# A change to a kernel

A Trainium2 kernel in raw Bass. Each change is traced through the code before it is run; then its result is given, and at the end why.

## The inputs

From the reference program:

~~~python
D_MODEL = 1024
BATCH = 1
SEQ = 256
DEPTH = 2
GRID_W = 64
CTX_LEN = 256
N_FOURIER_GROUPS = 4
FOURIER_GROUP_DIM = D_MODEL // 8
FOURIER_WIDTH = N_FOURIER_GROUPS * FOURIER_GROUP_DIM
N_SGU_HEADS = 4
SGU_HEAD_DIM = D_MODEL // 8
SGU_WIDTH = N_SGU_HEADS * SGU_HEAD_DIM
CHUNK = 128
EVEN_IN_WIDTH = FOURIER_WIDTH + 2 * SGU_WIDTH
EVEN_OUT_WIDTH = FOURIER_WIDTH + SGU_WIDTH
NA_HEADS = 16
NA_HEAD_DIM = D_MODEL // NA_HEADS
WIN_H = 8
WIN_W = 16
D_FF = 2816
CONV_W = 3
N_MOD = 6
EPS = 1e-6
NEG_INF = -1e30
N_EVEN = (DEPTH + 1) // 2
N_ODD = DEPTH // 2
DEPTH_2 = 1
HEAD_DIM = 64
DIL_GROUPS = ((128, 1), (512, 4), (2048, 16))
DIL_HEADS = 4
DIL_WIDTH = len(DIL_GROUPS) * DIL_HEADS * HEAD_DIM
DIL_OUT = DIL_HEADS * HEAD_DIM
SWA_Q_HEADS = 16
SWA_KV_HEADS = 2
SWA_REP = SWA_Q_HEADS // SWA_KV_HEADS
SWA_WINDOW = 128
SWA_Q_WIDTH = SWA_Q_HEADS * HEAD_DIM
SWA_KV_WIDTH = SWA_KV_HEADS * HEAD_DIM
N_ALIBI_HEADS = SWA_Q_HEADS + len(DIL_GROUPS) * DIL_HEADS
TOP_K = 4
def setup_inputs(seed=0):
    out = dict(first_inputs(seed))
    for name, value in second_inputs(seed + 1).items():
        if name != "x":
            out[name + "_2"] = value
    return out
def setup_inputs(seed=0):
    import zlib
    import numpy as np
    out = dict(_drawn_inputs(seed))
    spreads = {}
    factors = {'odd_q_g': 8.0,
     'odd_k_g': 6.639,
     'odd_rpb': 8.0,
     'ffn_conv_b': 4.31,
     'sinks_2': 4.992,
     'router_b_2': 2.901,
     'b_gate_2': 8.0,
     'b_up_2': 8.0,
     'b_down_2': 6.484,
     'ln2_b_2': 2.842}
    for name, (base, spread) in spreads.items():
        noise = np.random.default_rng([zlib.crc32(name.encode()), seed]).standard_normal(out[name].shape)
        drawn = base * np.exp(spread * noise) if base else spread * noise
        out[name] = __import__('jax').numpy.asarray(drawn.astype(out[name].dtype))
    for name, factor in factors.items():
        out[name] = (out[name] * factor).astype(out[name].dtype)
    return out
~~~

## The kernel

This version passes the check below. Parts that the changes do not touch are left out, as marked.

~~~python
from contextlib import ExitStack
import numpy as np
import concourse.bass as bass
from concourse import mybir
F32 = mybir.dt.float32
F32R = mybir.dt.float32r
I32 = mybir.dt.int32
U32 = mybir.dt.uint32
ALU = mybir.AluOpType
ACT = mybir.ActivationFunctionType
AX = mybir.AxisListType.X
ADD, MULT, SUB, MAX, MIN = ALU.add, ALU.mult, ALU.subtract, ALU.max, ALU.min
P = 128
D = 1024
KC = D // P
L = 256
FF = 2816
FC = FF // P
NE = 32
CAP = 64
NOV = 4 * L // CAP
SLOT = 4096
# ... lines 23 to 32 left out
NB = 560
# ... lines 34 to 38 left out
def build(nc, a, out):
    def sb(name, shape, dt=F32):
        return nc.alloc_sbuf_tensor(name, shape, dt)
    def over(name, shape, base):
        return nc.alloc_sbuf_tensor_at(name, shape, F32R, offset=base)
# ... lines 44 to 57 left out
    xT = sb("xT", [P, KC, 512])
# ... lines 59 to 61 left out
    big = sb("big", [P, 12288])
# ... lines 63 to 69 left out
    xs_ = [over("x_hi", [P, KC, L], b_h), over("x_lo", [P, KC, L], b_h + 4 * KC * L)]
# ... lines 71 to 76 left out
    bc = sb("bc", [P, NB])
    ones = sb("ones", [P, P])
    onesd = sb("onesd", [P, P])
    epsc = sb("epsc", [P, 2])
    at_ = nc.alloc_sbuf_tensor_at("at", [P, 6, 512], F32, offset=b_wk)
# ... lines 82 to 85 left out
    part = [sb(f"part{i}", [P, 512]) for i in range(2)]
    zz = sb("zz", [P, 1024])
    nrm = sb("nrm", [P, 12])
    zb = [zz[:, 512 * i:512 * i + 512] for i in range(2)]
    bias_ = over("bias", [P, 1024], b_wk)
# ... lines 91 to 99 left out
    wkf = nc.alloc_sbuf_tensor_at("wk_flat", [P, 2080], F32, offset=b_wk + 4 * 1024)
# ... lines 101 to 106 left out
    def sem(name):
        return ctx.enter_context(nc.semaphore(name))
# ... lines 109 to 126 left out
    s_xlo, s_mlo = sem("s_x_lo"), sem("s_merged_lo")
# ... lines 128 to 135 left out
    s_dist, s_rw = sem("s_dist"), sem("s_rw")
    s_dbias, s_wbias, s_sink = sem("s_dilated_bias"), sem("s_window_bias"), sem("s_sink")
    s_sig = sem("s_gates_sigmoid")
    s_stat, s_lroot = sem("s_ln_stats"), sem("s_ln_root")
    s_rwsum, s_g8, s_diag = sem("s_router_sums"), sem("s_gain_cols"), sem("s_diagonals")
    s_rused = sem("s_residual_used")
    s_late = [sem("s_bgate0"), sem("s_bgate1"), sem("s_bup0"), sem("s_bup1")]
    s_late2 = [sem("s_bdown"), sem("s_ln2g"), sem("s_ln2b")]
    s_bhi, s_blo, s_sel4 = sem("s_bias_hi"), sem("s_bias_lo"), sem("s_sel4")
    s_gate, s_gneg, s_gexp = sem("s_router"), sem("s_router_neg"), sem("s_router_exp")
    s_w = [sem(f"s_expert{i}") for i in range(7)]
    s_wused = [sem(f"s_expert_used{i}") for i in range(7)]
    s_sel = sem("s_chosen")
    s_E = sem("s_pair_rows")
    s_h, s_sigm = sem("s_moe_hidden"), sem("s_moe_sigmoid")
    s_scat = sem("s_scattered")
    s_led = sem("s_ledger")
    s_ovi, s_ovs = sem("s_overflow_list"), sem("s_overflow_sel")
# ... lines 154 to 160 stand in the diff
        up = a["ffn_w_up"][l].rearrange("(k p) n -> p k n", p=P)
        down = a["ffn_w_down"][l].rearrange("(k p) n -> p k n", p=P)
        return ([[((0, KC, 256), up[:, :, 256 * i:256 * i + 256]),
                  ((2048, KC, 256), up[:, :, FF + 256 * i:FF + 256 * i + 256])] for i in range(FC // 2)] +
                [[((0, 11, 256), down[:, 11 * n:11 * n + 11, 256 * i:256 * i + 256])]
                 for i in range(4) for n in range(2)])
    w2 = a["w_in_2"]
    W = [cols_of(a["even_w_in"], 512 * i, 512) for i in range(3)]
    W += [cols_of(a["even_w_out"], 512 * i, 512) for i in range(2)]
    W_UP = [len(W)]
    W += ffn_tiles(0)
    W_QKV = len(W)
    W += [cols_of(a["odd_w_qkv"], 512 * i, 512) for i in range(6)]
    W_Z = len(W)
    W += [[((0, 16, ZW), a["zwin"][n].rearrange("p (h m) -> p h m", h=16))] for n in range(2)]
    W_O = len(W)
    W += [cols_of(a["odd_w_o"], 512 * i, 512) for i in range(2)]
# ... lines 178 to 187 left out
    W_PB = len(W)
# ... lines 189 to 193 left out
    cum = [sum(npc[:t]) for t in range(NW + 1)]
    landed = [16 * sum(len(W[u]) for u in range(t % 3, t + 1, 3)) for t in range(NW)]
    hpl = [sum(u not in RAWS for u in range(t)) % 2 for t in range(NW)]
# ... lines 197 to 199 left out
    def wpair(t, i=0):
        off, x, y = W[t][i][0]
        return tuple(view(wr, SLOT * s + off, x, y) for s in (SL_B + hpl[t], t % 3))
# ... lines 203 to 205 left out
    MPLACE = [SL_B, SL_C, SL_B + 1, 2] + [SL_C] * 20
# ... lines 207 to 213 left out
    def take(e, name, hold=False, bank=None, by=None):
        b = bank
        while b is None:
# ... lines 217 to 224 left out
        fulls[b] += by is None
# ... lines 226 to 229 left out
    def emptied(name):
        b, n = full[name]
        return s_free[b], n
    def bank(name):
        return ps[full[name][0]]
# ... lines 235 to 238 left out
    def half(pair_, *idx):
        return tuple(v[idx] for v in pair_)
    def hpart(k, lo, hi):
        return tuple(v[:, k, lo:hi] for v in hs_)
# ... lines 243 to 247 left out
    hz0 = [sum(KC * (NT[i] // L) for i in range(q)) for q in range(5)]
    dg0 = [sum(NT[i] // P for i in range(q)) for q in range(5)]
    sqacc = [(zb[1] if q == 2 else wk[3][:, 0:512])[:, 0:NT[q]] for q in range(4)]
    rdg = wk[2][:, 0:512]
    fT, uT, vN, Bc = view(big, 0, 4, 512), view(big, 2048, 4, 512), view(big, 4096, 4, 512), view(big, 6144, 16, 256)
    dft = big[:, 10240:11520]
    dftc, cl, sl = dft[:, 0:256], view(dft, 256, 2, L), view(dft, 768, 2, L)
    wsT = view(big, 11520, 4, P)
    gT = view(big, 0, FC, 512)
    qT, kT, vv = view(big, 0, KC, L), view(big, 2048, KC, 512), view(big, 6144, 4, D)
    bm = [hT[:, i, :] for i in range(4)]
    gq8 = sm[0][:, 0:1]
    rw = view(big, 12032, KC, NE)
    aq, ak, bq, bk = view(big, 0, 6, L), view(big, 1536, 6, L), view(big, 3072, 8, L), view(big, 5120, 2, L)
    av, bv = view(big, 5632, 2, 768), view(big, 7168, 2, P)
    sg = [view(big, 7936 + 2048 * i, KC, L) for i in range(2)]
    dist, dist_b = view(ring, SLOT * SL_C, 2, 3, L), view(ring, SLOT * SL_C + 6 * L, 256)
    dbias = [xT[:, 2 * i:2 * i + 2, L:512] for i in range(4)]
    wbias = [view(ring, SLOT * SL_C + 2560 + 256 * i, 256) for i in range(4)]
    ROWS = ((0, P + 1), (P + 1, 2 * P + 1))
    yN, bdn = view(big, 0, 2, D), big[0:NE, 2048:3072]
# ... lines 269 to 277 stand in the diff
    lg, oh, gk = view(big, 5376, 2, NE), view(big, 5440, 8, NE), view(big, 5696, 8, NE)
    Mt, G, pos = view(big, 5952, 2, NE), view(big, 6016, 2, NE), view(big, 6080, 2, NE)
    GT = big[0:NE, 6144:6400]
    top, i4, ex4 = view(big, 6400, 2, 20), view(big, 6440, 2, 4), view(big, 6448, 2, 4)
    ov = big[:, 6480:7040]
    ovE, ovB = ov[:, 144:160], ov[:, 160:176]
    XT = [view(big, 7040 + 1024 * i, KC, P) for i in range(2)]
    HT = [view(big, 9088 + 1024 * i, KC, P) for i in range(2)]
    SgT = [big[:, 11136 + 256 * i:11392 + 256 * i] for i in range(2)]
    hflat, xflat = (v[:, :, :].rearrange("p a b -> p (a b)") for v in (hT, xT))
    hid = view(hflat, 0, 3, D)
    Sx = [view(hflat, 3072 + 512 * i, 2, 2, P) for i in range(2)]
    ySB = [view(xflat, 1024 * i, 2, 512) for i in range(2)]
    HALF = (slice(0, CAP), slice(CAP, 2 * CAP))
    oneh, selb = ov[:, 192:224], ov[:, 224:256]
    psel = [[ov[:, 256 + 2 * z + n:257 + 2 * z + n] for n in range(2)] for z in range(2)]
    gsel = [[ov[:, 260 + 2 * z + n:261 + 2 * z + n] for n in range(2)] for z in range(2)]
# ... lines 295 to 301 stand in the diff
    PIECES = [(LAST + 2, 0, 2), (LAST + 2, 2, 4), (LAST + 4, 0, 2), (LAST + 4, 2, 4), (LAST + 6, 0, 2), (LAST + 6, 2, 3), (LAST + 6, 3, 4), (LAST + 8, 0, 2), (LAST + 8, 2, 4),
              (LAST + 10, 0, 2), (LAST + 10, 2, 3), (LAST + 10, 3, 4)]
# ... lines 304 to 310 stand in the diff
            return filled(("O", u // 4)) if u // 2 % 2 else (s_no, u // 4 + 1)
        if u >= 8:
            return filled(("ob", (u - 8) // 2))
        return filled(("oa", u // 4)) if u // 2 % 2 else (s_no, 8 + u // 4 + 1)
    def mix_unit(u):
        return u // 4, u // 2 % 2, 2 * (u // 4) + u % 2
    def shuffled(v):
        return v.rearrange("p (a c) -> p c a", c=4)
    def straight(v):
        return v.rearrange("p (c a) -> p c a", c=4)
    def restored(v):
        return v.rearrange("p (c a) -> p a c", c=4)
    def tokens(v):
        return v.rearrange("p (a c) -> p a c", c=4)
    def na_unit(u):
        return u // 4, u // 2 % 2, 2 * (u // 4) + u % 2
    def turned(v):
        return v.rearrange("p (k q) -> p q k", k=KC)
# ... lines 329 to 337 left out
    def pe(e):
        def mod_rows(m):
# ... lines 340 to 342 left out
            wt = view(ring, SLOT * MPLACE[m], KC, 512)
            for h in range(2):
                for g in range(4):
                    ins = e.matmul(pt[32 * g:32 * g + 32, :], s2[:, 2 * g + h, :], wt[:, 2 * g + h, :],
                                   start=h == 0, stop=h == 1, skip_group_check=True)
# ... lines 348 to 355 left out
        def warm(pt, n):
            for _ in range(n):
                e.matmul(pt[:, 0:384], ident, konst[:, 0:384], start=True, stop=True)
        def sum_tokens(q):
# ... lines 360 to 362 left out
            for t in range(NT[q] // P):
                e.matmul(pt[:, t:t + 1], sqacc[q][:, P * t:P * t + P], onesd[:, 0:1], start=True, stop=False)
                ins = e.matmul(pt[:, t:t + 1], part[1][:, P * t:P * t + P], onesd[:, 0:1], start=False, stop=True)
            ins.then_inc(fullsem(("ss", q)))
        def spread_tokens(q, n):
            pt = take(e, ("rr", q), hold=True)
            warm(pt, n)
# ... lines 370 to 373 left out
        def rows(name, T, t, c, i=0, pair_=None, ready=None, ks=KC):
            pt = take(e, name)
            w = wpair(t, i)
            for k in range(ks):
                if ready:
                    ready(k)
                r = hpart(k, 0, T) if pair_ is None else half(pair_, slice(None), k)
                ins = mm3(e, pt[:, 0:T], half(w, slice(None), k, slice(P * c, P * c + P)), r, k == 0, k == ks - 1)
            ins.then_inc(fullsem(name))
        def abreast(names, T, ws, ready, pair_=None, q=None, n=0):
            pts = [take(e, name, hold=q == 0) for name in names]
            warm(pts[0], n)
            for k in range(KC):
                ready(k)
                r = hpart(k, 0, T) if pair_ is None else half(pair_, slice(None), k)
# ... lines 389 to 392 left out
            if q is not None:
# ... lines 394 to 421 left out
        for c in range(4):
            rows(("u", c), 512, 1, c)
# ... lines 424 to 475 left out
        for i in range(2):
            e.wait_ge(s_wlo, cum[4 + i])
            for c in range(4):
                rows(("eo", 4 * i + c), 512, 3 + i, c,
                     ready=(lambda k: e.wait_ge(*emptied(("a", k))) if k < 4 else e.wait_ge(s_alo, k - 3))
# ... lines 481 to 486 left out
        def ffn(l, T, q, mods_at):
            ready_h = lambda k: e.wait_ge(s_hlo, hz0[q] + (T // L) * (k + 1))
            due = None
            for i in range(FC // 2):
# ... lines 491 to 495 left out
                else:
                    for name, (c, v) in zip(names, ((0, 0), (0, 1), (1, 0), (1, 1))):
                        rows(name, T, t, c, v)
                        if due is not None:
# ... lines 500 to 505 left out
            for i in range(4):
                pts = [take(e, ("d", l, 2 * i + c)) for c in range(2)]
                for n in range(2):
# ... lines 509 to 511 left out
                    for c in range(2):
# ... lines 513 to 524 left out
                        elif c == 1:
# ... lines 526 to 533 left out
        def headsum(g):
# ... lines 535 to 537 left out
            e.matmul(pt[:, 0:n], half64, part[g % 2][:, 0:n], start=True, stop=True).then_inc(fullsem(("hn", g)))
# ... lines 539 to 542 left out
        for g in range(4, 16):
# ... lines 544 to 552 left out
            rows(("qk", g), L if g < 8 else 512, t, g % 4)
# ... lines 554 to 568 left out
        for step in range(19):
# ... lines 570 to 578 left out
                             stop=True).then_inc(fullsem(("S", 2 * step + z)))
# ... lines 580 to 607 left out
            if due is not None:
# ... lines 609 to 615 left out
        for i in range(2):
            t = W_O + i
            e.wait_ge(s_wlo, cum[t + 1])
            for c in range(4):
                rows(("wo", 4 * i + c), L, t, c, pair_=o_,
                     ready=(lambda k: e.wait_ge(*emptied(("O", k)))) if i == c == 0 else None)
# ... lines 622 to 626 left out
        for m, dst in ((0, "aq"), (1, "aq"), (2, "ak"), (3, "ak"), (4, "av"), (5, "av"), (6, "bq"), (7, "bq")):
            t, n = W_MIX + m, MIXW[m][1]
            e.wait_ge(s_wlo, cum[t + 1])
            if dst == "av":
                w = wpair(t)
                for i in range(2):
                    pt = take(e, ("av", m - 4, i))
                    for k in range(KC):
                        ins = mm3(e, pt[:, 0:n], half(xs_, slice(None), k, slice(P * i, P * i + P)),
                                  half(w, slice(None), k), k == 0, k == KC - 1)
                    ins.then_inc(fullsem(("av", m - 4, i)))
                wlast[t] = filled(("av", m - 4, 1))
                continue
            names = [(dst, j[dst] + c) for c in range(n // P)]
            j[dst] += n // P
            if m == 0:
                abreast(names, L, [(wpair(t), c) for c in range(n // P)], lambda k: e.wait_ge(s_xlo, k + 1), pair_=xs_)
            else:
                for c, name in enumerate(names):
                    rows(name, L, t, c, pair_=xs_)
            wlast[t] = filled(names[-1])
        e.wait_ge(s_raw[W_BKV % 3], landed[W_BKV])
# ... lines 649 to 658 stand in the diff
            for k in range(KC):
                ins = e.matmul(pt[:, 0:P], xT[:, k, P * n:P * n + P], wt[:, k, P:2 * P], start=k == 0, stop=k == KC - 1)
            ins.then_inc(fullsem(("bv", n)))
        wlast[W_BKV] = filled(("bv", 1))
        pt = take(e, ("rs", 0))
        e.wait_ge(s_rwsum, 1)
        e.matmul(pt[:, 0:64], ones[:, :], sums, start=True, stop=True).then_inc(fullsem(("rs", 0)))
        def gate(i, d):
            t = W_GATE + 2 * i + d // 4
            if d % 4 == 0:
                e.wait_ge(s_wlo, cum[t + 1])
            rows(("gt", i, d), L, t, d % 4, pair_=xs_)
            wlast[t] = filled(("gt", i, d))
        for step in range(15):
            if step < 4:
                c, n = step // 2, step % 2
                pts = [take(e, ("S2", 2 * step + z)) for z in range(2)]
                if n == 0:
# ... lines 677 to 687 left out
            elif step < 12:
# ... lines 689 to 725 left out
            elif step >= 7:
# ... lines 727 to 747 left out
        for d in range(KC):
            rows(("pa", d), L, W_PA, d, pair_=oa_, ks=2,
                 ready=(lambda k: e.wait_ge(*emptied(("oa", k)))) if d == 0 else None)
        wlast[W_PA] = filled(("pa", KC - 1))
        for i in range(2):
            e.wait_ge(s_wlo, cum[W_PB + i + 1])
            for c in range(4):
                rows(("pb", 4 * i + c), L, W_PB + i, c, pair_=ob_,
                     ready=(lambda k: e.wait_ge(*emptied(("ob", k)))) if i == c == 0 else None)
            wlast[W_PB + i] = filled(("pb", 4 * i + 3))
        def turn_rows(d):
            if d == 0:
                for n in range(2):
                    take(e, ("lgt", n), hold=True)
            if d % 4 == 0:
                for n in range(2):
                    take(e, ("z", n, d // 4), hold=True)
            e.wait_ge(*emptied(("wx", d)))
            if d == 0:
                e.wait_ge(*emptied(("rs", 0)))
            for n in range(2):
                x = xT[:, d, P * n:P * n + P]
# ... lines 770 to 775 stand in the diff
                               skip_group_check=True)
                if d == KC - 1:
                    ins.then_inc(fullsem(("lgt", n)))
        for i in range(2):
# ... lines 780 to 789 stand in the diff
            held.discard(full["lgt", n][0])
# ... lines 791 to 796 stand in the diff
        e.matmul(pt[:, NE:2 * NE], tri, Mt[:, 1, :], start=False, stop=True).then_inc(fullsem(("pos", 0)))
        def banks_of(b):
            return ((4, 5), (6, 7)) if b % 2 == 0 else ((6, 7), (4, 5))
        def gather(b, at):
            for hf in range(2):
                pt = take(e, ("xt", b, hf), bank=at[hf])
                if hf == 0:
                    e.wait_ge(s_sel, 2 * b + 1)
                if b == 0 and hf == 0:
                    for n in range(2):
                        for i in range(2):
                            e.wait_ge(*emptied(("z", n, i)))
                for c in range(4):
                    for n in range(2):
                        ins = e.matmul(pt[:, P * c:P * c + P], yN[:, n, P * (4 * hf + c):P * (4 * hf + c) + P], Sx[turn_of(b)][:, 0, n, :],
                                       start=n == 0, stop=n == 1)
                ins.then_inc(fullsem(("xt", b, hf)))
        def turn_gates(b, at):
# ... lines 815 to 819 left out
        def scatter(b):
            for n in range(2):
# ... lines 822 to 824 left out
                for q in range(2):
                    if b == 0:
                        take(e, ("acc", q, n), bank=2 * q + n, by=(s_fin, q + 1))
                    ins = e.matmul(ps[2 * q + n][:, :], SgT[turn_of(b)][:, P * q:P * q + P], ySB[turn_of(b)][:, n, :],
                                   start=b == 0, stop=False, skip_group_check=True)
            ins.then_inc(s_scat)
        def last_scatter(b):
            for q in range(2):
                for n in range(2):
                    if q == 0:
                        e.wait_ge(*emptied(("y", b, n)))
                    ins = e.matmul(ps[2 * q + n][:, :], SgT[turn_of(b)][:, P * q:P * q + P], ySB[turn_of(b)][:, n, :], start=False,
                                   stop=False, skip_group_check=True)
                ins.then_inc(s_fin)
        def both(pts, lhs, u, first, second):
            for k in range(KC):
                if k == 4:
                    e.wait_ge(*second)
                v = u + 2 * (k // 4)
                if k % 4 == 0 and v not in in_pieces:
                    for z in range(2):
                        e.wait_ge(*landed_expert(v + z))
                for i, (x, k0, _) in enumerate(PIECES):
                    if (x, k0) == (v, k % 4):
                        e.wait_ge(s_piece[i], 32)
                for hf in range(2):
# ... lines 851 to 860 stand in the diff
                            ins.then_inc(s_wused[nth(v + z) % 7])
                    if k == KC - 1 and hf == 0 and first:
                        ins.then_inc(fullsem(first))
        def pair(b, E, nxt):
            u = 12 * b
            G, U = banks_of(b)
            for v in range(2):
                names = [("gu"[v], b, hf) for hf in range(2)]
                pts = [take(e, names[hf], bank=(G, U)[v][hf]) for hf in range(2)]
                if v == 0:
                    e.wait_ge(*emptied(("xt", b, 0)))
                both(pts, XT[turn_of(b)], u + 4 * v, None, emptied(("xt", b, 1)))
                if v == 0:
                    if b < NE // 2:
                        e.wait_ge(s_E, b + 1)
                    else:
                        e.wait_ge(s_ovs, b - NE // 2 + 1)
                if b == 0:
                    e.wait_ge(s_blo, v + 1)
                r = slice(64 * v, 64 * v + 64)
                for hf in range(2):
                    e.matmul(pts[hf][:, :], E[r, :], bias_[r, 512 * hf:512 * hf + 512], start=False, stop=False,
                             skip_group_check=True).then_inc(fullsem(names[hf]))
# ... lines 884 to 903 left out
        def ledger(b):
# ... lines 905 to 914 left out
            if b in (6, 10):
# ... lines 916 to 918 left out
                for n in range(2):
                    e.matmul(ps[2 * n + i][:, :], ones[:, :], dgB, start=False, stop=False, skip_group_check=True)
                e.wait_ge(*emptied(("G", i)))
                for n in range(2):
                    ins = e.matmul(ps[2 * n + i][:, :], alphaI, res[n], start=False, stop=False, skip_group_check=True)
# ... lines 924 to 931 left out
            if b == 5:
                e.wait_ge(*emptied(("gT", 0)))
                e.wait_ge(s_late2[0], 16)
                for n in range(2):
                    for i in range(2):
                        e.matmul(ps[2 * n + i][:, :], GT[:, P * n:P * n + P], bdn[:, 512 * i:512 * i + 512], start=False,
                                 stop=False, skip_group_check=True)
# ... lines 939 to 971 left out
    def dve(e):
        steps = [0]
        def mark(ins):
            steps[0] += 1
            ins.then_inc(s_dve, 1)
            return s_dve, steps[0]
# ... lines 978 to 1002 left out
        def sum_square(q, k):
# ... lines 1004 to 1006 left out
            e.tensor_tensor(sqacc[q], sqacc[q], part[k % 2][:, 0:NT[q]], ADD).then_inc(s_sqsum, 1)
        def norm(q, between):
# ... lines 1009 to 1018 left out
            def scale(k):
# ... lines 1020 to 1026 left out
                for i in range(T // L):
                    hs = slice(L * i, L * i + L)
                    e.scalar_tensor_tensor(h[:, hs], xT[:, k, hs], amuls[l][:, 16 * n + 2 * k + i:16 * n + 2 * k + i + 1],
                                           bank(("rr", q))[:, hs], MULT, MULT).then_inc(s_hz, 1)
            scale(0)
            for k in range(KC):
# ... lines 1033 to 1041 left out
                between(k)
# ... lines 1043 to 1046 left out
        def gated_add(name, c, l, part_, T):
            e.wait_ge(*filled(name))
            for s in range(T // L):
                x = xT[:, c, L * s:L * s + L]
# ... lines 1051 to 1105 left out
        for g in range(4):
            bs = bc[:, P * g:P * g + P].unsqueeze(1).to_broadcast([P, 4, P])
# ... lines 1108 to 1133 left out
        def ffn(l, T, mods_at):
            ns = T // L
            due = None
            for i in range(FC // 2):
                lo(W_UP[l] + i + 1)
                for j in (2 * i, 2 * i + 1):
# ... lines 1140 to 1148 left out
                    if due is not None:
# ... lines 1150 to 1208 left out
        for step in range(20):
# ... lines 1210 to 1215 left out
                    e.tensor_tensor_reduce(at_[:, u % 6, :], bank(("S", u))[:, :], bm[u % 4], 1.0, 3.0e38, ADD, MIN,
                                           sm[u % 8][:, 1:2]).then_inc(freesem(("S", u)), 1)
# ... lines 1218 to 1229 left out
            if due is not None:
# ... lines 1231 to 1245 left out
        for k in range(KC):
            e.wait_ge(s_ahi, 16 + k + 1)
            e.tensor_tensor(straight(xs_[1][:, k, :]), shuffled(xT[:, k, 0:L]), straight(xs_[0][:, k, :].bitcast(F32)),
                            SUB).then_inc(s_xlo, 1)
        j = {"aq": 0, "bq": 0}
        for m, dst in ((0, "aq"), (1, "aq"), (2, "ak"), (3, "ak"), (4, "av"), (5, "av"), (6, "bq"), (7, "bq")):
            lo(W_MIX + m + 1 if m < 7 else W_GATE)
            if dst in j:
                to = {"aq": aq, "bq": bq}[dst]
                for c in range(MIXW[m][1] // P):
                    name = dst, j[dst] + c
                    e.wait_ge(*filled(name))
                    o, x = to[:, name[1], :], bank(name)[:, 0:L]
# ... lines 1259 to 1263 left out
        rwb = view(part[0], 0, KC, NE)
        e.wait_ge(s_rw, 16)
        at = mark(e.tensor_tensor(rwb, rw, bl, MULT))
        e.wait_ge(*at)
        at = mark(e.tensor_tensor(rw, rw, gl, MULT))
# ... lines 1269 to 1271 left out
        rb = bc[:, BCOLS["rb"]:BCOLS["rb"] + NE]
# ... lines 1273 to 1276 left out
        for step in range(15):
            if step < 12:
                for u in (2 * step, 2 * step + 1):
# ... lines 1280 to 1288 left out
                    else:
# ... lines 1290 to 1296 left out
                        e.tensor_scalar(st[:, 2:4], st[:, 0:2], bc[:, sink:sink + 1], None,
# ... lines 1298 to 1331 left out
        lo(W_PB)
# ... lines 1333 to 1338 left out
        for d in range(KC):
            if d % 4 == 0:
                lo(W_PB + d // 4 + 1)
            e.wait_ge(*filled(("pb", d)))
            e.tensor_tensor(sg[1][:, d, :], sg[1][:, d, :], bank(("pb", d))[:, 0:L], MULT).then_inc(freesem(("pb", d)), 1)
            e.wait_ge(*emptied(("pb", d)))
            e.tensor_tensor(sg[0][:, d, :], sg[0][:, d, :], sg[1][:, d, :], ADD).then_inc(s_merged, 1)
            e.wait_ge(s_merged, d + 1)
            e.wait_ge(s_ahi, 34 + d + 1)
            e.tensor_tensor(xs_[1][:, d, :], sg[0][:, d, :], xs_[0][:, d, :].bitcast(F32), SUB).then_inc(s_mlo, 1)
        for d in range(KC):
            x = xT[:, d, 0:L]
            e.wait_ge(*filled(("wx", d)))
            e.scalar_tensor_tensor(tokens(x), tokens(x), ALPHA, restored(bank(("wx", d))[:, 0:L]), MULT,
                                   ADD).then_inc(freesem(("wx", d)), 1)
            if d < 4:
                lo(W_PB + 3, d, d + 1)
            elif d < 6:
                e.wait_ge(s_bhi, 1)
                r = slice(64 * (d - 4) + NE, 64 * (d - 4) + 2 * NE)
                e.tensor_tensor(bias_[r, :], zz[r, :], bias_[r, :].bitcast(F32), SUB).then_inc(s_blo, 1)
            elif d == 6:
# ... lines 1361 to 1378 stand in the diff
            e.wait_ge(*emptied(("lgt", n)))
            at = mark(e.max(top[:, n, 0:8], lg[:, n, :]))
        e.wait_ge(*at)
        e.tensor_scalar(top[:, :, 8:9], top[:, :, 0:1], -1.0, None, MULT).then_inc(s_gneg, 1)
        for n in range(2):
            at = mark(e.max_index(topi[:, 8 * n:8 * n + 8], top[:, n, 0:8], lg[:, n, :]))
        e.wait_ge(*at)
        at = mark(e.tensor_copy(i4, topi[:, :].rearrange("p (n k) -> p n k", n=2)[:, :, 0:4]))
        def flat8(v):
            return v.rearrange("p n k -> p (n k)").unsqueeze(2).to_broadcast([P, 8, NE])
        e.wait_ge(*at)
        at = mark(e.tensor_tensor(oh, iota[:, 0:NE].unsqueeze(1).to_broadcast([P, 8, NE]), flat8(i4), ALU.is_equal))
        e.wait_ge(*at)
        for n in range(2):
            e.tensor_reduce(Mt[:, n, :], oh[:, 4 * n:4 * n + 4, :].rearrange("p k e -> p e k"), AX,
                            ADD).then_inc(s_gate, 1)
        e.wait_ge(s_gate, 2)
        e.wait_ge(*filled(("pos", 0)))
# ... lines 1397 to 1399 left out
        at = mark(e.tensor_scalar(pos, pos, -1.0, None, ADD))
# ... lines 1401 to 1571 left out
        for n in range(2):
            e.wait_ge(s_fin, n + 1)
            for i in range(2):
                at = tail(e.bn_stats(bst[n][:, i, :], accs[n][i][:, :]))
# ... lines 1576 to 1590 left out
    aggr_at, spread_at, out_at, at_st = {}, {}, {}, {}
    def act(e):
        def hi(t, p0=0, p1=4):
            for p in range(p0, min(p1, npc[t])):
                o = slice(SLOT * (SL_B + hpl[t]) + 1024 * p, SLOT * (SL_B + hpl[t]) + min(1024 * p + 1024, width[t]))
                if p == 0:
                    if hprev[t] is not None:
# ... lines 1598 to 1606 left out
        def square(q, k):
# ... lines 1608 to 1611 left out
            e.activation(part[k % 2][:, 0:NT[q]] if k else sqacc[q], xT[:, k, 0:NT[q]], ACT.Square).then_inc(s_sq, 1)
        def root(q):
            e.wait_ge(*filled(("ss", q)))
            e.activation(nrm[:, 0:NT[q] // P], bank(("ss", q))[:, 0:NT[q] // P], ACT.Sqrt,
                         bias=epsc[:, 0:1]).then_inc(freesem(("ss", q)), 1)
        def shift(q, k0=0, k1=KC):
            l, n, T = q // 2, q % 2, NT[q]
            for k in range(k0, k1):
                for i in range(T // L):
                    hs = slice(L * i, L * i + L)
                    e.wait_ge(s_hz, hz0[q] + (T // L) * k + i + 1)
                    e.activation(hs_[0][:, k, hs], wk[(0, 1, 3)[k % 3]][:, hs], ACT.Identity,
                                 bias=modcol(l, 3 * n, k, i)).then_inc(s_hhi, 1)
        e.dma_start(cols[:, :], a["cols"]).then_inc(s_cols, 16)
        e.dma_start(konst[:, :], a["konst"]).then_inc(s_konst, 16)
        e.dma_start(bc[:, :], a["rows"].to_broadcast([P, NB])).then_inc(s_rows, 16)
# ... lines 1628 to 1630 left out
        e.activation(nrm[:, 8:9], epsc[:, 0:1], ACT.Sqrt)
# ... lines 1632 to 1657 left out
        for n in range(4):
            e.wait_ge(s_vsum, n + 1)
            e.activation(sm[n][:, 4:8], sm[n][:, 0:4], ACT.Sqrt, bias=epsc[:, 0:1], scale=1.0 / P).then_inc(s_vroot, 1)
# ... lines 1661 to 1678 left out
        def ffn(l, T, mods_at):
            for i in range(FC // 2):
                hi(W_UP[l] + i + 1)
                for j in (2 * i, 2 * i + 1):
# ... lines 1683 to 1685 left out
                    elif T == 512:
# ... lines 1687 to 1690 left out
                    e.activation(x, bank(("ug", l, j))[:, 0:T], ACT.Identity, bias=col("cb", 22 * l + j),
# ... lines 1692 to 1709 left out
            for i in range(4):
# ... lines 1711 to 1714 left out
                for c in range(2):
                    if l == 0:
                        if i == c == 0:
                            e.activation(nrm[:, 8:9], epsc[:, 0:1], ACT.Sqrt)
# ... lines 1719 to 1724 left out
        def head_square(g):
# ... lines 1726 to 1729 left out
            e.activation(part[g % 2][:, 0:n], bank(("qk", g))[:, 0:n], ACT.Square).then_inc(s_hsq, 1)
        def head_root(g):
# ... lines 1732 to 1735 left out
            e.activation(wk[g % 2][:, 0:n], bank(("hn", g))[:, 0:n], ACT.Sqrt,
                         bias=epsc[:, 0:1]).then_inc(freesem(("hn", g)), 1)
# ... lines 1738 to 1753 left out
        for step in range(20):
            if step < 16:
                for u in (2 * step, 2 * step + 1):
                    S, st = at_[:, u % 6, :], sm[u % 8]
                    e.wait_ge(*emptied(("S", u)))
                    e.activation(S, S, ACT.Exp, bias=st[:, 1:2], scale=-1.0, accum_out=st[:, 3:4]).then_inc(s_exp, 1)
# ... lines 1760 to 1775 left out
        for i in range(4):
            e.dma_start(zz[NE * i:NE * i + NE, :], (a["b_gate_2"], a["b_up_2"])[i // 2]).then_inc(s_late[i], 16)
        e.activation(nrm[:, 8:9], epsc[:, 0:1], ACT.Sqrt)
# ... lines 1779 to 1786 left out
        for k in range(KC):
            e.wait_ge(*emptied(("d", 1, k)))
            e.copy(straight(xs_[0][:, k, :]), shuffled(xT[:, k, 0:L])).then_inc(s_ahi, 1)
# ... lines 1790 to 1805 left out
        for step in range(16):
            if step < 12:
                for u in (2 * step, 2 * step + 1):
                    S, st = at_[:, u % 6, :], sm[u % 8]
                    e.wait_ge(*emptied(("S2", u)))
                    if u < 8:
                        e.activation(S, S, ACT.Exp, bias=st[:, 2:3], scale=-1.0, accum_out=st[:, 4:5]).then_inc(s_exp, 1)
                        continue
                    e.wait_ge(s_sink, u - 8 + 2)
                    for n, (at, w) in enumerate(ROWS):
                        ins = e.activation(S[:, at:at + w], S[:, at:at + w], ACT.Exp, bias=st[:, 2 + n:3 + n], scale=-1.0,
# ... lines 1817 to 1833 left out
                copied(("gt", step // 8, step % 8), sg[step // 8][:, step % 8, :], L)
            if step == 14:
                copied(("gt", 1, 7), sg[1][:, 7, :], L)
            if step in (1, 5, 9):
                hi(W_GATE + 1 + step // 4)
            if step == 12:
                hi(W_PA)
        hi(W_PB)
        for i in range(2):
            e.wait_ge(*emptied(("gt", i, KC - 1)))
            e.activation(sg[i], sg[i], ACT.Sigmoid).then_inc(s_sig, 1)
        for d in range(KC):
            if d % 4 == 0:
                hi(W_PB + d // 4 + 1)
            e.wait_ge(s_merged, d + 1)
            e.copy(xs_[0][:, d, :], sg[0][:, d, :]).then_inc(s_ahi, 1)
        hi(W_PB + 3)
        for i in range(4):
# ... lines 1852 to 1863 stand in the diff
                             scale=lr[n]).then_inc(freesem(("z", n, i)), 1)
        def gathered(b):
            if b == 0:
                e.wait_ge(s_g8, 256)
            e.wait_ge(*filled(("xt", b, 1)))
            for c in range(4):
                ins = e.activation(XT[turn_of(b)][:, 4 + c, :], bank(("xt", b, 1))[:, P * c:P * c + P], ACT.Identity,
                                   bias=g8b8[:, 12 + c:13 + c], scale=g8b8[:, 4 + c:5 + c])
            ins.then_inc(freesem(("xt", b, 1)), 1)
        def gates_turned(b):
            e.wait_ge(*filled(("sgt", b)))
            e.copy(SgT[turn_of(b)], bank(("sgt", b))[:, 0:2 * P]).then_inc(freesem(("sgt", b)), 1)
        def sigmoid(b, hf):
            e.wait_ge(*emptied(("g", b, hf)))
            cs = slice(512 * hf, 512 * hf + 512)
            if b and hf == 0:
                e.wait_ge(s_h, 2 * b)
            e.activation(hid[:, 2, cs], hid[:, 0, cs], ACT.Sigmoid, scale=1.702).then_inc(s_sigm, 1)
# ... lines 1882 to 1890 left out
        for n in range(2):
            ins = e.activation(ex4[:, n, :], top[:, n, 0:4], ACT.Exp, bias=top[:, n, 8:9], accum_out=top[:, n, 9:10])
# ... lines 1893 to 1923 left out
        for n in range(2):
            e.wait_ge(*aggr_at[n])
            e.activation(sm[n][:, 0:1], wk[n][:, 17:18], ACT.Sqrt, bias=epsc[:, 1:2]).then_inc(s_troot, 1)
            e.wait_ge(*spread_at[n])
            for i in range(2):
                e.activation(zN[:, n, 512 * i:512 * i + 512], accs[n][i][:, :], ACT.Identity, bias=sm[n][:, 2:3],
                             scale=sm[n][:, 1:2]).then_inc(s_xhat, 1)
    def pool(e):
# ... lines 1932 to 1934 left out
        e.memset(epsc[:, 0:1], 1e-6).then_inc(s_fill, 1)
        e.memset(epsc[:, 1:2], 1e-5).then_inc(s_fill, 1)
# ... lines 1937 to 1953 left out
        sinks = bc[:, BCOLS["sink"]:BCOLS["sink"] + 16]
# ... lines 1955 to 1980 left out
    def sync(e):
# ... lines 1982 to 1993 left out
        for i in range(2):
            ks = slice(4 * i, 4 * i + 4)
            e.dma_start(xT[:, ks, :], a["xT"].rearrange("p (k t) -> p k t", k=KC)[:, ks, :]).then_inc(s_x[i], 16)
# ... lines 1997 to 2032 left out
        d4 = a["dist"].rearrange("(r c) (g n k) -> c n r g k", c=4, g=4, n=2)
        for c in range(4):
            for n in range(2):
                p0 = 64 * (c % 2) + 32 * n
                e.dma_start(dist[p0:p0 + 32, c // 2, :, :], d4[c, n][:, 0:3, :]).then_inc(s_dist, 16)
        e.dma_start(dist_b, a["dist"][:, 6 * L + P + 1:6 * L + 2 * P + 1 + P]).then_inc(s_dist, 16)
        g8 = a["cols"].rearrange("(b k) c -> c b k", k=KC)
        for t in range(W_O + 3, NW - 2):
            w(t)
            i, c = divmod(t - W_O - 5, KC)
            if 0 <= i < 2:
                e.dma_start(g8b8[16 * c:16 * c + 16, 8 * i:8 * i + 8], g8[COLS[("l1g", "l1b")[i]] + c],
                            allow_slow_non_contiguous=True).then_inc(s_g8, 16)
        wg, wu, wd = a["w_gate_2"], a["w_up_2"], a["w_down_2"]
        def of_load(r):
            return (wg, wu, wd)[r // 4], r % 2, r // 2 % 2
        def expert(u):
            src, z, hf = of_load(u % 12)
# ... lines 2051 to 2058 stand in the diff
            if u not in in_pieces:
                e.dma_start(view(ring, SLOT * XS[nth(u) % 7], SLOT), src[2 * (u // 12) + z].rearrange(
                    "(p k) n -> p (k n)", k=KC)[:, SLOT * hf:SLOT * hf + SLOT]).then_inc(s_w[nth(u) % 7], 16)
            if u in in_pieces and z == 1:
                for i, (x, k0, k1) in enumerate(PIECES):
                    for y in range(2 * (x == u - 1)):
                        e.dma_start(view(ring, SLOT * XS[nth(x + y) % 7], SLOT)[:, D * k0:D * k1], src[
                            2 * (u // 12) + y].rearrange("(p k) n -> p (k n)", k=KC)[
                            :, SLOT * hf + D * k0:SLOT * hf + D * k1]).then_inc(s_piece[i], 16)
        e.wait_ge(*filled(("ob", KC - 1)))
        expert(0)
        w(NW - 2)
        e.wait_ge(*emptied(("S2", 23)))
        e.wait_ge(*filled(("pa", KC - 1)))
        expert(1)
        w(NW - 1)
        e.wait_ge(*wlast[NW - 3])
        expert(2)
        e.wait_ge(*filled(("T2", 23)))
        e.wait_ge(s_mlo, KC)
        expert(7)
        expert(8)
        e.wait_ge(*wlast[NW - 2])
        expert(3)
        expert(4)
        e.wait_ge(*wlast[NW - 1])
        expert(5)
        expert(6)
# ... lines 2087 to 2093 stand in the diff
                for i in range(2):
                    e.dma_start(l2row[i], a["ln2_2"][i:i + 1, :]).then_inc(s_late2[1 + i], 16)
        e.wait_ge(s_ovi, 2)
        n_ov = e.value_load(ovi[0:1, 16:17], min_val=0, max_val=NOV)
        with ExitStack() as more:
            for i in range(NOV // 2):
                more.enter_context(e.If(n_ov > 2 * i))
                for r in range(12):
                    u = 12 * (NE // 2 + i) + r
                    src, z, hf = of_load(r)
                    x = e.value_load(ovi[0:1, 2 * i + z:2 * i + z + 1], min_val=0, max_val=NE - 1)
                    e.wait_ge(s_wused[nth(u) % 7], nth(u) // 7)
                    e.dma_start(view(ring, SLOT * XS[nth(u) % 7], 4, D), src[bass.ds(x, 1), :, :].rearrange(
                        "o (p k) n -> p (o k) n", k=KC)[:, 4 * hf:4 * hf + 4, :]).then_inc(s_w[nth(u) % 7], 16)
        for n in range(2):
            for i in range(2):
                cs = slice(512 * i, 512 * i + 512)
                e.wait_ge(*out_at[n, i])
# ... lines 2112 to 2149 left out
def kernel(**inputs):
# ... lines 2151 to 2166 left out
    arrays = {
        "xT": xt, "cols": np.concatenate(cols, 1),
        "rows": np.concatenate([x["even_b_s"].reshape(1, -1), x["router_b_2"], x["sinks_2"]], 1),
# ... lines 2170 to 2180 left out
    for n, v in arrays.items():
        v = asc(v)
        feed[f"in_{n}_dram"] = v
        aps[n] = nc.dram_tensor(f"in_{n}_dram", v.shape, _mybir.dt.from_np(v.dtype), kind="ExternalInput").ap()
# ... lines 2185 to 2188 left out
~~~

## The check

Each version is built for the chip and then run in the instruction-level simulator with its race detector on. The run must end, and the outputs must be finite and agree with the reference within bounds. A version can fail by a data race, a semaphore race, a deadlock, NaN or inf, wrong values, a read of memory that it has not written, or a refusal by the build. The simulator fills memory that was never written with NaN and refuses most reads of bytes that still belong to an earlier tile.

## Change 1, to the kernel above

~~~diff
--- before.py
+++ after.py
@@ -154,7 +154,8 @@
     s_fin, s_tail, s_troot, s_out = sem("s_fin"), sem("s_tail"), sem("s_tail_root"), sem("s_out")
     s_alpha, s_xhat = sem("s_alpha"), sem("s_tail_normed")
     s_piece = [sem(f"s_last_pair{i}") for i in range(12)]
-    s_early = [sem(f"s_early{i}") for i in range(3)]
+    s_early = [sem(f"s_early{i}") for i in range(4)]
+    s_turn7 = sem("s_rows_but_last")
     def cols_of(w, c0, n):
         return [((0, KC, n), w.rearrange("(k p) n -> p k n", p=P)[:, :, c0:c0 + n])]
     def ffn_tiles(l):
@@ -269,9 +270,9 @@
     zN = view(big, 7040, 2, D)
     l2g, l2b = big[:, 3072:4096], big[:, 4096:5120]
     sums, lst = part[1][:, 0:64], part[1][:, 64:128]
-    lbst = [lst[:, 12 * n:12 * n + 12].rearrange("p (i s) -> p i s", i=2) for n in range(2)]
-    lmv = [lst[:, 24 + 2 * n:26 + 2 * n] for n in range(2)]
-    lrt, lr, lnm = ([lst[:, o + n:o + n + 1] for n in range(2)] for o in (32, 34, 36))
+    lbst = [lst[:, 18 * n:18 * n + 18].rearrange("p (i s) -> p i s", i=3) for n in range(2)]
+    lmv = [lst[:, 36 + 2 * n:38 + 2 * n] for n in range(2)]
+    lrt, lr, lnm = ([lst[:, o + n:o + n + 1] for n in range(2)] for o in (40, 42, 44))
     l2row = [zz[0:1, :], xT[0:1, 6:8, :].rearrange("p a b -> p (a b)")]
     dgG, dgB = wkf[:, 0:512], wkf[:, 512:1024]
     res = [xT[:, 4 + n, :] for n in range(2)]
@@ -295,7 +296,13 @@
     accs = [[ps[2 * n + i] for i in range(2)] for n in range(2)]
     EARLY = {7: (big[:, 9088:10112], big[:, 10112:11136], big[:, 8064:9088], wkf[:, 0:1024]),
              8: (big[:, 3072:4096], big[:, 4096:5120], big[:, 2048:3072], xT[:, 0:4, L:512]),
-             9: (xT[:, 4:8, L:512], wkf[:, 1024:2048], zz[:, :], big[:, 11136:12160])}
+             9: (xT[:, 4:8, L:512], wkf[:, 1024:2048], zz[:, :], big[:, 11136:12160]),
+             10: (xT[:, 0:4, 0:L], xT[:, 4:8, 0:L], (part[0][:, :], part[1][:, :]), (bc[:, 0:512], big[:, 6480:6992]))}
+    def early_half(u, k, hf):
+        to = EARLY[u][k]
+        if type(to) is tuple:
+            return to[hf]
+        return to[:, 2 * hf:2 * hf + 2, :] if len(to.shape) == 3 else to[:, 512 * hf:512 * hf + 512]
     def nth(u):
         return u if u < 7 else u - len(EARLY)
     LAST = 12 * (NE // 2 - 1)
@@ -304,7 +311,7 @@
     in_pieces = {u + z for u, _, _ in PIECES for z in range(2)}
     def landed_expert(u):
         if u in EARLY:
-            return s_early[u - 7], 64
+            return s_early[u - 7], 16 * sum(2 if type(to) is tuple else 1 for to in EARLY[u])
         return s_w[nth(u) % 7], 16 * sum(x not in in_pieces and x not in EARLY and nth(x) % 7 == nth(u) % 7 for x in range(u + 1))
     def rows_used(kind, u):
         if kind == "na":
@@ -649,10 +656,10 @@
         wt = wraw(W_BKV)
         for g in range(2):
             pt = take(e, ("bk", g))
-            for r0 in (0, 64):
-                for k in range(KC):
+            for k in range(KC):
+                for r0 in (0, 64):
                     ins = e.matmul(pt[r0:r0 + 64, 0:L], wt[:, k, 64 * g:64 * g + 64], xT[:, k, 0:L], start=k == 0,
-                                   stop=k == KC - 1)
+                                   stop=k == KC - 1, skip_group_check=True)
             ins.then_inc(fullsem(("bk", g)))
         for n in range(2):
             pt = take(e, ("bv", n))
@@ -770,6 +777,8 @@
                 ins = e.transpose(bank(("z", n, d // 4))[:, P * (d % 4):P * (d % 4) + P], x, ident)
                 if d % 4 == 3:
                     ins.then_inc(fullsem(("z", n, d // 4)))
+                elif d == KC - 2:
+                    ins.then_inc(s_turn7)
             for n in range(2):
                 x = xT[:, d, P * n:P * n + P]
                 ins = e.matmul(bank(("lgt", n))[:, 0:NE], x, rw[:, d, :], start=d == 0, stop=d == KC - 1,
@@ -780,10 +789,12 @@
             e.wait_ge(s_wlo, cum[W_PB + 2 + i + 1])
             for c in range(4):
                 d = 4 * i + c
-                rows(("wx", d), L, W_PB + 2 + i, c, pair_=xs_,
-                     ready=(lambda k: e.wait_ge(s_mlo, k + 1)) if d == 0 else None)
-                if d:
-                    turn_rows(d - 1)
+                def between(k):
+                    if d == 0:
+                        e.wait_ge(s_mlo, k + 1)
+                    elif k == 4:
+                        turn_rows(d - 1)
+                rows(("wx", d), L, W_PB + 2 + i, c, pair_=xs_, ready=between)
             wlast[W_PB + 2 + i] = filled(("wx", 4 * i + 3))
         turn_rows(KC - 1)
         for n in range(2):
@@ -791,6 +802,7 @@
             for i in range(2):
                 held.discard(full["z", n, i][0])
         pt = take(e, ("pos", 0))
+        warm(pt, 6)
         e.wait_ge(s_gate, 2)
         e.matmul(pt[:, 0:NE], tri, Mt[:, 0, :], start=True, stop=True)
         e.matmul(pt[:, NE:2 * NE], ones[:, :], Mt[:, 0, :], start=True, stop=False)
@@ -851,10 +863,8 @@
                     for z in range(2):
                         if v + z not in EARLY:
                             wt = view(ring, SLOT * XS[nth(v + z) % 7], 4, D)[:, k % 4, 512 * hf:512 * hf + 512]
-                        elif len(EARLY[v + z][k % 4].shape) == 3:
-                            wt = EARLY[v + z][k % 4][:, 2 * hf:2 * hf + 2, :]
                         else:
-                            wt = EARLY[v + z][k % 4][:, 512 * hf:512 * hf + 512]
+                            wt = early_half(v + z, k % 4, hf)
                         ins = e.matmul(pts[hf][HALF[z], :], lhs[:, k, HALF[z]], wt, start=k == 0, stop=False,
                                        skip_group_check=True)
                         if k % 4 == 3 and hf == 1 and v + z not in EARLY:
@@ -1361,18 +1371,20 @@
                 for n in range(2):
                     e.wait_ge(*filled(("z", n, 0)))
                     mark(e.bn_stats(lbst[n][:, 0, :], bank(("z", n, 0))[:, :]))
+                e.wait_ge(s_turn7, 2)
+                for n in range(2):
+                    mark(e.bn_stats(lbst[n][:, 1, :], bank(("z", n, 1))[:, 0:384]))
         for n in range(2):
             e.wait_ge(*filled(("z", n, 1)))
-            at = mark(e.bn_stats(lbst[n][:, 1, :], bank(("z", n, 1))[:, :]))
+            at = mark(e.bn_stats(lbst[n][:, 2, :], bank(("z", n, 1))[:, 384:512]))
             e.wait_ge(*at)
             at_st[n] = mark(e.bn_aggr(lmv[n], lbst[n]))
-            e.wait_ge(*at_st[n])
-            e.tensor_copy(lrt[n], lmv[n][:, 1:2]).then_inc(s_stat, 1)
         e.wait_ge(*at_rb)
         for n in range(2):
             e.wait_ge(s_lroot, n + 1)
             at = mark(e.reciprocal(lr[n], lrt[n]))
             e.wait_ge(*at)
+            e.wait_ge(*at_st[n])
             e.tensor_scalar(lnm[n], lmv[n][:, 0:1], lr[n], -1.0, MULT, MULT).then_inc(s_stat, 1)
             e.wait_ge(*filled(("lgt", n)))
             e.scalar_tensor_tensor(lg[:, n, :], bank(("lgt", n))[:, 0:NE], lr[n], rb, MULT, ADD).then_inc(freesem(("lgt", n)), 1)
@@ -1852,12 +1864,12 @@
             e.wait_ge(s_late[i], 16)
         e.wait_ge(*filled(("T2", 23)))
         e.copy(bias_[:, :], zz[:, :]).then_inc(s_bhi, 1)
-        e.activation(lst[:, 42:43], epsc[:, 0:1], ACT.Sqrt)
+        e.activation(lst[:, 46:47], epsc[:, 0:1], ACT.Sqrt)
+        for n in range(2):
+            e.wait_ge(*at_st[n])
+            e.activation(lrt[n], lmv[n][:, 1:2], ACT.Sqrt, bias=epsc[:, 1:2]).then_inc(s_lroot, 1)
         for n in range(2):
             e.wait_ge(s_stat, n + 1)
-            e.activation(lrt[n], lrt[n], ACT.Sqrt, bias=epsc[:, 1:2]).then_inc(s_lroot, 1)
-        for n in range(2):
-            e.wait_ge(s_stat, 2 + n + 1)
             for i in range(2):
                 e.activation(yN[:, n, :].rearrange("p (k q) -> p k q", k=KC)[:, :, 64 * i:64 * i + 64],
                              bank(("z", n, i))[:, :].rearrange("p (q k) -> p k q", k=KC), ACT.Identity, bias=lnm[n],
@@ -2051,8 +2063,12 @@
             if u in EARLY:
                 for i, to in enumerate(EARLY[u]):
                     rows_ = src[z].rearrange("(p k) n -> p k n", k=KC)[:, 4 * hf + i, :]
-                    e.dma_start(to, rows_ if len(to.shape) == 2 else rows_.rearrange("p (a b) -> p a b", b=L)).then_inc(
-                        s_early[u - 7], 16)
+                    if type(to) is tuple:
+                        for x in range(2):
+                            e.dma_start(to[x], rows_[:, 512 * x:512 * x + 512]).then_inc(s_early[u - 7], 16)
+                    else:
+                        e.dma_start(to, rows_ if len(to.shape) == 2 else rows_.rearrange("p (a b) -> p a b", b=L)
+                                    ).then_inc(s_early[u - 7], 16)
                 return
             if u >= 7:
                 e.wait_ge(s_wused[nth(u) % 7], nth(u) // 7)
@@ -2087,7 +2103,9 @@
         e.wait_ge(s_blo, 2)
         e.wait_ge(*filled(("lgt", 1)))
         expert(9)
-        for u in range(10, 12 * (NE // 2)):
+        e.wait_ge(*emptied(("lgt", 1)))
+        expert(10)
+        for u in range(11, 12 * (NE // 2)):
             expert(u)
             if u == 24:
                 e.dma_start(bdn, a["b_down_2"]).then_inc(s_late2[0], 16)
~~~

### Trace

1. The diff, in order.
 - Semaphores: `s_early` grows from 3 to 4, and `s_turn7` is new.
 - `lst` layout inside `part[1][:, 64:128]`: three bn_stats records per n, with `lmv`, `lrt`, `lr`, `lnm` moved up.
 - `EARLY[10]`: `xT[:, 0:4, 0:L]`, `xT[:, 4:8, 0:L]`, both `part` tiles, `bc[:, 0:512]` and `big[:, 6480:6992]`; also `early_half`, and the landed count in `landed_expert`.
 - bk matmuls: k loop outermost, alternating row halves.
 - `turn_rows`: `s_turn7` increment at d = 6. wx loop: `turn_rows(d - 1)` moves to k = 4.
 - `warm(pt, 6)` on the pos bank.
 - `both` uses `early_half`.
 - DVE: bn_stats split 512/384/128; the `lrt` copy is removed.
 - ACT: Sqrt reads `lmv` directly; the `s_stat` wait becomes n + 1.
 - sync: tuple DMAs in `expert`; `expert(10)` after `emptied(("lgt", 1))`.

2. lst offsets. Records take 0:18 and 18:36, `lmv` 36:40, `lrt` 40:42, `lr` 42:44, `lnm` 44:46, scratch 46. All lie inside 64 columns without overlap. In `part[1]`, `lr` is columns 106:108 and `lnm` 108:110.

3. `EARLY[10]` counts and shapes. The items issue 1+1+2+2 DMAs of 16, so 96; `landed_expert(10)` gives 16*6 = 96. `of_load(10)` is `w_down`, z = 0, hf = 1. In `both` with u = 8, k = 4..7 gives v = 10, z = 0. k%4 = 0 reads `[P, 2, 256]` of xT, k%4 = 2 reads `part[hf]`, k%4 = 3 reads `bc` or `big`. `nth(11)` = 7, slot 0, and `expert(11)` waits `s_wused[0]` >= 1, so the seven-slot rotation holds.

4. bk order. Does alternating halves break the accumulation? Rows 0:64 and 64:128 are different quadrants of one bank, and the Trainium skill's PSUM page says `first_mm` clears only the quadrants written. Each half's start at k = 0 leaves the other alone. Closed.

5. wx interleave. At d = 1, k = 4, `turn_rows(0)` takes two lgt and two z banks while wx 1 is open. It waits `emptied(("wx", 0))`, which DVE gives after the finished group 0. At d = 5, four banks are held and four remain; wx 5 has one and z(·,1) takes two. The bank-choice lines inside `take` are left out, but nothing printed makes it return the bank just taken. For d = 0, `between` waits `s_mlo` as before; the closure is called in its own iteration.

6. Can `s_turn7` deadlock? DVE frees wx 6 by its `scalar_tensor_tensor` and only then enters `elif d == 6` and waits `s_turn7` >= 2. PE reaches `turn_rows(6)` in wx 7 at k = 4, waits wx 6 emptied, and transposes. Nothing in wx 7 before that needs a later DVE step: the low parts of W_PB+3 are made at d < 4. No cycle.

7. PSUM on z(n,1). DVE reads columns 0:384 after both d = 6 transposes. The next PE write to those banks is `turn_rows(7)`, which waits `emptied(("wx", 7))`; DVE raises that after the bn_stats in its FIFO. Ordered, so no bank conflict. The last record, 384:512, waits filled z(n,1).

8. Statistics chain. ACT waits `at_st[n]`, reads `lmv`, writes `lrt`, increments `s_lroot`. DVE waits `s_lroot` n+1, takes the reciprocal, waits its mark, then waits `at_st[n]` and writes `lnm` with `s_stat` +1. ACT then waits `s_stat` n+1, which is 1 and 2, matching two increments. The removed copy took its own `s_stat` pair with it. This closes.

9. `warm(pt, 6)` writes the just-taken pos bank 0:384 and the first pos matmul restarts with start=True. Same engine, in order; closed.

10. `expert(10)`: who still uses its destinations? The sync path is `s_blo` 2, filled lgt 1, `expert(9)`, `emptied(("lgt", 1))`, `expert(10)`. In `expert`, `if u in EARLY:` issues the DMAs and returns before the `s_wused` wait, so no further wait guards them.
 - `xT[:, :, 0:L]`: the last printed PE readers are transposes and lgt matmuls; filled lgt 1 is the final one, in PE order. Closed.
 - `bc[:, 0:512]`: `rows` concatenates `even_b_s` (512), then router bias and sinks, so `rb` lies above. The `even_b_s` reads are long past. Closed on the printed lines.
 - `big[:, 6480:6992]` is `ov`; its writers are in left-out lines, so it stays undecided.
 - `part[0]`: `rwb` feeds the router sums, finished before `rs`. Closed.

11. `part[1]` remains. The DMA `e.dma_start(to[x], ...)` with to[1] = `part[1][:, :]` writes all 512 columns, 106:110 included. ACT reads these in `e.activation(yN[:, n, :]..., bias=lnm[n], scale=lr[n])`, four instructions for n, i = (0,0), (0,1), (1,0), (1,1), increments on `freesem(("z", n, i))`. Does the wait on `emptied(("lgt", 1))` cover them?

12. That increment is on DVE's `scalar_tensor_tensor(lg[:, n, :], ..., lr[n], rb, ...)` for n = 1. Before it DVE waits `s_lroot` 2, its own marks and filled lgt. `s_lroot` 2 comes from ACT's second Sqrt, which precedes all four yN activations. So the increment proves that DVE has finished reading `lr[1]`, and says nothing of ACT's yN reads. On the contrary, ACT may start the n = 1 pair only at `s_stat` 2, raised one DVE instruction before the lgt release.

13. Is there another path? `s_blo` 2 and filled lgt 1 come from DVE at d = 5 and from PE, both independent of yN. PE's gather waits `emptied(("z", n, i))`, but the DMA does not wait on PE's gather. So the DMA write to `part[1]` and ACT's reads of `lr`, `lnm` have no ordering. The Trainium skill gives DMA and engines separate SBUF ports and engines run independently, so only a semaphore could order them. With only some small DMA latency as distance, four activations over 512 columns, each about 186 ns plus 0.833 ns per element and more per pointer operand, last above 2 µs; overlap is plausible in time also.

14. Weighing. The counts, the interleave, the bn_stats split and the statistics chain close. The fault found is the missing edge from ACT's yN activations to `expert(10)`'s write of `part[1]`; it is present on every schedule. The `ov` range is a possible second conflict that cannot be decided. The forecast is a data race on `part[1]`, reported before weights corrupt the normalisation.

Verdict before the run: it fails with a data race (chance of passing: 7 in 100).

### Result

The version failed with a data race.

~~~text
RaceCondition: Single-core race (core 0)
WRITE(part1) without proper synchronization with prior op READ(part1) which is Activation instruction #762, but this WRITE is only synchronized with Activation instructions through #760. The current op is SDMA packets on HWDGE queue of SP (qSPDynamicHW) engines 0,1,2,3,4,5,6,7,8,9,10,11,12,13,14,15 (#168 on engine 0).
Prior Instruction I-17145 : ACT Activation out=[dt.float32@big_set+64:[[12288, 128], [128, 8], [1, 64]]] in=[dt.float32@ps5_set:[[512, 128], [1, 8], [8, 64]], dt.float32@part1_set+108:[[512, 128], [1, 1]], dt.float32@part1_set+106:[[512, 128], [1, 1]], 0] func=ActivationFunctionType.Identity  update:S[s_bank_free5]++1
Current Instruction I-18085 :  SP DMACopy out=[dt.float32@part1_set:[[512, 128], [1, 512]]] in=[dt.float32@in_w_down_2_dram_set+6656:[[8192, 128], [1, 512]]] queue=qSPDynamicHW mode=Copy oob_is_err=True cce_op=AluOpType.bypass single_packet=False ant_dge_precooked=True  update:S[s_early3]+=16
~~~

## Trying a fix

Steps 11 to 13 found it. The message's prior read, `part1` +108 and +106 into `big` +64, is `lnm[0]` and `lr[0]` for n = 0, i = 1; coverage ends at #760, before #762. Waiting for the last activation's release, ("z", 1, 1), covers all four.

~~~diff
--- before.py
+++ after.py
@@ -2105,4 +2105,5 @@
         expert(9)
         e.wait_ge(*emptied(("lgt", 1)))
+        e.wait_ge(*emptied(("z", 1, 1)))
         expert(10)
         for u in range(11, 12 * (NE // 2)):
~~~

ACT runs in order, so the release of z(1,1) comes after every read of `lr` and `lnm`. It depends on no load that stands behind `expert(10)`, so a deadlock is unlikely, and no count changes. The main risk is a hidden second fault: the sixth load fills `big[:, 6480:6992]`, which is `ov`, whose writers are left out. Likely they come after its use in pair 0, so passing is favoured. Chance of passing: 77 in 100.

The patched version passed the check.

The pass bears out the missing edge in the simulator; the patched version was not run on a chip. The patch cures the fault. All six loads of `expert(10)`, and the loads behind them in `sync`, now wait, though only the `part[1]` load needs it. "after every read of `lr` and `lnm`" holds for ACT alone; DVE's read of `lr[1]` is covered by the kept `emptied(("lgt", 1))`. The forecast on `ov`'s writers guesses at left-out lines.

## Why change 1 failed

The rule, from the message: a write must be synchronized with the earlier read of the same bytes. ACT's queue is strict FIFO on the Trainium skill's PSUM page, so the release of its last `yN` activation covers the earlier ones. Before the change no early load went into `part[1]`; unit 10 went to the ring slot `XS[0]` behind an `s_wused` wait.

A chip has the same gap, since no semaphore orders the write after the reads; `expert(9)`'s loads ahead on the queue may delay the write but guarantee nothing.

The trace in hindsight. The forecast was right. Steps 11 to 13 decided it: the `part[1]` write, the release that proves only the second Sqrt, and no other path. Recounted: 64+42 = 106, 64+44 = 108; 16*6 = 96; 11-4 = 7, slot 0.

Step 13's "overlap is plausible in time also" is a guess: it leaves out `expert(9)`'s four loads ahead on the queue. Step 3's u = 8 call, step 5's bank choice and step 10's `ov` rest on left-out lines. The patched version keeps the `ov` destination and the check reported nothing there, which settles that doubt for the simulator only.

To carry over. When a prefetch is given a scratch tile as destination, list every engine still reading or writing any column of it, and check that the waits before the DMA cover the last read and the last write of each such engine; a release from another engine that reads the same small values does not do so unless that engine had waited for those reads, itself or through another engine's wait.
